# A change to a kernel

A Trainium2 kernel in raw Bass. Each change is traced through the code before it is run; then its result is given, and at the end why.

## The inputs

From the reference program:

~~~python
D_MODEL = 1024
BATCH = 1
SEQ = 512
DEPTH = 1
DEC_BATCH = 8
DEC_SEQ = 4
PAST_LEN = 2048
PAGE_SIZE = 128
HEAD_DIM = 64
HEADS_PER_GROUP = 8
DIL_GROUPS = ((128, 1), (512, 4), (2048, 16))
N_DIL = len(DIL_GROUPS)
N_ATTN_HEADS = N_DIL * HEADS_PER_GROUP
ATTN_WIDTH = N_ATTN_HEADS * HEAD_DIM
ATTN_OUT = HEADS_PER_GROUP * HEAD_DIM
ROT_DIM = HEAD_DIM // 4
ROPE_THETA = 500000.0
QUERY_BLOCK = 128
CONV_WIDTH = D_MODEL
CONV_K = 3
N_EXPERT_GROUPS = 4
EXPERTS_PER_GROUP = 4
TOP_K_IN_GROUP = 2
D_EXPERT = 512
RMS_EPS = 1e-6
IN_COLS = 3 * CONV_WIDTH + 3 * ATTN_WIDTH + 2 * D_MODEL
kernel_name = 'hybrid_conv_dilattn_hmoe_step'
~~~

The reference program's inputs, by name, type and shape:

~~~text
x_prompt: float32 [1, 512, 1024]
x_sample: float32 [8, 4, 1024]
cache_k1: float32 [1, 8, 128, 8, 64]
cache_v1: float32 [1, 8, 128, 8, 64]
cache_k2: float32 [1, 8, 512, 8, 64]
cache_v2: float32 [1, 8, 512, 8, 64]
cache_k3: float32 [1, 8, 2048, 8, 64]
cache_v3: float32 [1, 8, 2048, 8, 64]
state_conv: float32 [1, 8, 2, 1024]
c_prompt: float32 [1, 1024]
c_sample: float32 [8, 1024]
norm1_g: float32 [1, 1024]
norm2_g: float32 [1, 1024]
normf_g: float32 [1024]
w_ada: float32 [1, 1024, 6144]
b_ada: float32 [1, 6144]
w_in: float32 [1, 1024, 9728]
conv_w: float32 [1, 3, 1024]
w_conv_out: float32 [1, 1024, 1024]
w_attn_out: float32 [1, 512, 1024]
w_o: float32 [1, 1024, 1024]
w_rg: float32 [1, 1024, 4]
b_rg: float32 [1, 4]
w_re: float32 [1, 1024, 16]
b_re: float32 [1, 16]
w1: float32 [1, 4, 4, 1024, 512]
w3: float32 [1, 4, 4, 1024, 512]
w2: float32 [1, 4, 4, 512, 1024]
~~~

## The kernel

This version passes the check below. Parts that the changes do not touch are left out, as marked.

~~~python
from contextlib import ExitStack
import concourse.bass as bass
from concourse import mybir
F32 = mybir.dt.float32
F32R = mybir.dt.float32r
BF16 = mybir.dt.bfloat16
U16 = mybir.dt.uint16
I32 = mybir.dt.int32
ALU = mybir.AluOpType
ACT = mybir.ActivationFunctionType
AX = mybir.AxisListType
P = 128
D = 1024
KC = D // P
SEQ = 512
DEC_B, DEC_T = 8, 4
NS = DEC_B * DEC_T
NT = SEQ + NS
HALF = NT // 2
TILES = SEQ // P
HD = 64
HEADS = 8
GROUPS = 3
AC = HEADS * HD // P
WINDOWS = (128, 512, 2048)
SCALE = HD ** -0.5
EPS = 1e-6
NEG = -3.0e38
NE, DE = 16, 512
# ... lines 30 to 41 left out
C_P = 4 * KC
D_P = KC
A0, C0 = B_P, B_P + A_P
D0 = C0 + C_P
N_P = D0 + D_P
RING = 4
# ... lines 48 to 57 stand in the diff
UNITS = TILES
# ... lines 59 to 68 stand in the diff
    prompt_kv = ((k1_p, v1_p), (k2_p, v2_p), (k3_p, v3_p))
# ... lines 70 to 74 left out
    class Region:
        def __init__(self, at):
            self.at = at
        def __call__(self, name, shape, dt=F32):
            n = 2 if dt in (BF16, U16) else 4
            for s in shape[1:]:
                n *= s
            t = nc.alloc_sbuf_tensor_at(name, shape, dt, offset=self.at)
            self.at += -(-n // 32) * 32
            assert self.at <= top, (name, self.at, top)
            return t
    keep = Region(base)
    ident = keep("ident", [P, P])
    small = keep("small", [P, 96])
# ... lines 89 to 95 stand in the diff
    last2 = keep("last2", [P, KC, 2 + 2 * DEC_B])
    stat = keep("stat", [P, 8])
    rstd = keep("rstd", [P, 8])
# ... lines 99 to 101 left out
    adar = Region(yb_at)("adar", [P, RING, 2, BLOCK])
    yb = keep("yb", [P, KC, NT])
    hHi = keep("hHi", [P, KC, NT], F32R)
    hraw = Region(keep.at)("hraw", [P, KC, NT])
    hLo = keep("hLo", [P, KC, NT], F32R)
    wraw = keep("wraw", [P, RING, KC, P])
    whi = keep("whi", [P, RING, KC, P], F32R)
    wlo = keep("wlo", [P, RING, KC, P], F32R)
    c_region = keep.at
    QB = keep("QB", [P, GROUPS, AC, DEC_B, NS])
# ... lines 112 to 139 left out
    nb = r("nb", [P, 2])
# ... lines 141 to 175 left out
    ybHi = Region(toks_at)("ybHi", [P, KC, NT], F32R)
    ybLo = Region(yb_at)("ybLo", [P, KC, NT], F32R)
# ... lines 178 to 189 stand in the diff
    h2_at = r.at
    mixHi = r("mixHi", [P, KC, NT], F32R)
    bcp = r("bcp", [P, KC, P])
    bcs = r("bcs", [P, KC, NS])
    op = r("op", [P, 2, NT])
# ... lines 195 to 232 stand in the diff
    xgT = r("xgT", [P, 2, KC, TS])
# ... lines 234 to 240 left out
    r = Region(h2_at)
    e2Hi = r("e2Hi", [P, FC, D], F32R)
# ... lines 243 to 251 stand in the diff
    yb2 = r("yb2", [P, TILES + 1, D])
    junk3 = r("junk3", [P, D])
    psum = nc.alloc_psum_tensor("psum", [P, 8, 512], F32)
# ... lines 255 to 265 left out
    w1_v = w1[0].rearrange("g e (k p) f -> (g e) p k f", p=P)
    w3_v = w3[0].rearrange("g e (k p) f -> (g e) p k f", p=P)
    w2_v = w2[0].rearrange("g e (k p) f -> (g e) p k f", p=P)
    xp_v = x_prompt[0].rearrange("(n b a) d -> a b n d", b=4, a=TILES)
    yp_v = y_prompt[0].rearrange("(n b a) d -> a b n d", b=4, a=TILES)
    xall_v = x_prompt[0].rearrange("(n b a) d -> b n a d", b=4, a=TILES)
    xs_v = x_sample.rearrange("b q d -> (b q) d")
    ys_v = y_sample.rearrange("b q d -> (b q) d")
    def ada_source(nb, j):
        return wada[:, 2 * j:2 * j + 2, BLOCK * nb:BLOCK * nb + BLOCK]
# ... lines 276 to 294 left out
    SHIFTS = []
# ... lines 296 to 306 left out
        src = caches[0][kv][0, :, DEC_T:].rearrange("b r h d -> b (r h d)")
# ... lines 308 to 348 left out
        c, r_ = divmod(G - SLOTS_B, SLOTS_B)
# ... lines 350 to 353 left out
    with ExitStack() as ctx:
        def sem(name):
            return ctx.enter_context(nc.semaphore(name))
# ... lines 357 to 359 left out
        ada_in = [sem(f"ada_in{k}") for k in range(4)]
# ... lines 361 to 367 left out
        ada_pe = sem("ada_pe")
        ada_ev = sem("ada_ev")
        mrow_done = sem("mrow_done")
        mT_pe = sem("mT_pe")
        sq_done = sem("sq_done")
        ms_done = sem("ms_done")
        sqrt_done = sem("sqrt_done")
# ... lines 375 to 383 left out
        grp = sem("grp")
        bank_free = [sem("bank_free0"), sem("bank_free1")]
# ... lines 386 to 434 left out
        g_lo = sem("g_lo")
        xr_in = sem("xr_in")
        late_in = sem("late_in")
        op_done = sem("op_done")
        opT_pe = sem("opT_pe")
        x2_half = sem("x2_half")
        x2_done = sem("x2_done")
        op_half = sem("op_half")
# ... lines 443 to 455 stand in the diff
        pos_pe = sem("pos_pe")
# ... lines 457 to 462 left out
        e1_in = [sem("e1_in0"), sem("e1_in1")]
        e3_in = [sem("e3_in0"), sem("e3_in1")]
        e2_in = [sem("e2_in0"), sem("e2_in1")]
# ... lines 466 to 505 left out
        def _(sp):
# ... lines 507 to 542 left out
            for m in range(RING, C0):
# ... lines 544 to 546 left out
                if m == RING:
                    sp.wait_ge(ada_pe, len(ADA_FIRST))
# ... lines 549 to 556 stand in the diff
                if m < SHIFTS_AB + RING:
                    dst, src = SHIFTS[m - RING]
                    sp.dma_start(dst, src).then_inc(shift_out, 16)
# ... lines 560 to 583 left out
            with sp.Fori(0, KC - 1) as f:
                for j in range(RING):
                    shift_v3(bass.ds(f, 1), j)
                    sp.wait_ge(lo_done, 4 * f + (C0 + j + 1))
                    src, dst = branch_source(j, bass.ds(f * P + P, P))
                    sp.dma_start(dst, src).then_inc(raw_in[j], 16)
            for m in range(D0, N_P):
# ... lines 591 to 629 stand in the diff
            sp.dma_start(xg[:, 0, :], x_rows[2 * TS:3 * TS, :]).then_inc(xg_in[0], 16)
            with sp.Fori(1, pairs) as jp:
                for q in range(2):
                    e = sp.value_load(tab[0:1, bass.ds(2 * jp + q, 1)], min_val=0, max_val=NE - 1)
                    sp.wait_ge(a_pe, 2 * jp + (q - 1))
                    sp.dma_start(e1[:, q], w1_v[bass.ds(e, 1)].rearrange("e p k f -> (e p) k f")).then_inc(e1_in[q], 16)
# ... lines 636 to 656 left out
        def _(pe):
# ... lines 658 to 666 left out
            def modulation(bank, ring):
                for kk in range(2):
                    for j in range(RING):
                        mm = pe.matmul(psum[NS * j:NS * j + NS, bank, :], cT[:, 2 * j + kk, :], ring[:, j, kk, :],
                                       start=(kk == 0), stop=(kk == 1))
                mm.then_inc(ada_pe, 1)
# ... lines 673 to 698 left out
            for i in range(1, 4):
# ... lines 700 to 712 stand in the diff
                mm.then_inc(grp, 1)
# ... lines 714 to 889 left out
            def mixed_T(f):
                pe.wait_ge(op_done, f + 1)
                if f >= 1:
                    pe.wait_ge(x2_half, f)
                    pe.wait_ge(x2_done, f)
# ... lines 895 to 908 stand in the diff
                    src, rows_n = (bcp, P) if f % 2 else (bcs, NS)
                    for k in range(KC):
# ... lines 911 to 956 stand in the diff
                for s in range(tt + 1):
                    kk = P if s < TILES else NS
                    pe.matmul(psum[0:n, 5, 16 * tt:16 * tt + 16], (ones_b if s < tt else tri_b)[0:kk, 0:n],
                              chosen[0:kk, s, :], start=(s == 0), stop=(s == tt))
            for s in range(TILES + 1):
                kk = P if s < TILES else NS
# ... lines 963 to 976 stand in the diff
            pe.sem_inc(ye_pe, 4)
            pe.sem_inc(xgT_pe, 1)
            def rows_T(slot):
                for k in range(KC):
# ... lines 981 to 987 stand in the diff
                for q in range(2):
# ... lines 989 to 1015 left out
        def _(act):
# ... lines 1017 to 1145 left out
            with act.Fori(0, KC) as f:
                for j in range(RING):
                    split_hi(None, (j + LEAD) % RING, 16 * f + 16 * ((C0 + j + LEAD) // RING + 1), 8 * f + 2 * (C0 + j))
                    for t in range(2):
                        act.wait_ge(grp, 8 * f + (2 * (C0 + j) + t + 1))
# ... lines 1151 to 1153 left out
                            act.wait_ge(g_m1, 2 * f + (t + 3))
# ... lines 1155 to 1180 stand in the diff
            act.activation(rs1[:, 0], rs1[:, 11], ACT.Exp).then_inc(rt_act, 1)
# ... lines 1182 to 1225 left out
        def _(dve):
            local = [0]
            def own(ins):
                local[0] += 1
                ins.then_inc(dve_local, 1)
                dve.wait_ge(dve_local, local[0])
# ... lines 1232 to 1495 left out
            with dve.Fori(0, KC) as f:
                for j in range(RING):
                    split_lo((j + LEAD) % RING, 4 * f + (C0 + j + LEAD + 1))
                    for t in range(2):
# ... lines 1500 to 1502 left out
                        if j == 3:
# ... lines 1504 to 1512 left out
                            dve.tensor_scalar(hi, gmx[:, t, :], 1.0, None, ALU.mult).then_inc(g_hi, 1)
                            dve.wait_ge(g_hi, 2 * f + (t + 1))
                            dve.tensor_tensor(mixLo[:, bass.ds(f, 1), cols].rearrange("p k n -> p (k n)"),
                                              gmx[:, t, :], hi.bitcast(F32), ALU.subtract).then_inc(g_lo, 1)
            own(dve.tensor_scalar(A2[:, :, :], modT[:, 4 * KC:5 * KC, :], 1.0, None, ALU.add))
            own(dve.tensor_tensor(A2[:, :, :], A2[:, :, :], small[:, 56:64].unsqueeze(2).to_broadcast([P, KC, 9]),
                                  ALU.mult))
            def residual(f):
                if f == 0:
                    dve.wait_ge(xr_in, 16 * (4 * TILES + 1))
                dve.wait_ge(opT_pe, f + 1)
                if f == 0:
                    own(dve.memset(sqp[:, :, :], 1.0))
                cols = slice(P * f, P * f + P)
                dve.tensor_tensor(x2[:, 0:TILES, cols], psum[:, 2 + f % 2, :].rearrange("p (a n) -> p a n", n=P),
# ... lines 1528 to 1533 stand in the diff
                f = m - D0
# ... lines 1535 to 1537 left out
                for t in range(2):
# ... lines 1539 to 1542 left out
                    if t == 1:
                        ins.then_inc(op_half, 1)
                        ins = dve.tensor_tensor(op[:, f % 2, SEQ:NT].rearrange("p (b q) -> p b q", q=DEC_T),
# ... lines 1546 to 1557 stand in the diff
                        dve.tensor_copy(bcp[:, :, :], prm[:, :, 0:1].to_broadcast([P, KC, P])).then_inc(bc_done, 1)
                    else:
# ... lines 1560 to 1606 stand in the diff
            first_best(lg[:, :, 0:4], 0, 3, 2, 3, 4)
# ... lines 1608 to 1618 left out
            for r_ in range(2):
                own(dve.tensor_tensor(onehot[:, r_].rearrange("p t (g e) -> p t g e", g=4),
# ... lines 1621 to 1633 stand in the diff
            own(dve.scalar_tensor_tensor(onehot[:, 3], before, float(TS), ends[:, 5].unsqueeze(1).to_broadcast([P, 5, NE]),
                                         ALU.is_ge, ALU.mult))
            own(dve.tensor_tensor(onehot[:, 3], onehot[:, 3], cst[:, 80:80 + NE].unsqueeze(1).to_broadcast([P, 5, NE]),
# ... lines 1637 to 1646 stand in the diff
            own(dve.tensor_reduce(eidf[:, 0:TABLE], cmpt[:, :, :], AX.X, ALU.add))
# ... lines 1648 to 1653 left out
            own(dve.tensor_reduce(eidf[:, 47:48], eidf[:, 32:32 + more], AX.X, ALU.add))
# ... lines 1655 to 1666 stand in the diff
            dve.wait_ge(rt_act, 2)
# ... lines 1668 to 1674 left out
            def rows_T_copy(slot):
                dve.tensor_copy(xgT[:, slot, 0:4, :].rearrange("p k n -> p (k n)"), psum[:, 0, 0:4 * TS])\
                   .then_inc(xgT_ev, 1)
                dve.tensor_copy(xgT[:, slot, 4:8, :].rearrange("p k n -> p (k n)"), psum[:, 1, 0:4 * TS])\
# ... lines 1679 to 1690 stand in the diff
                        cols = slice(512 * n, 512 * n + 512)
                        dve.wait_ge(hi_done, 4 * jp + (N_P + 2 * q + n + 1))
# ... lines 1693 to 1704 left out
                    dve.tensor_tensor(hidLo[:, q].rearrange("p f n -> p (f n)"), h_q, hi.bitcast(F32),
                                      ALU.subtract).then_inc(g_lo, 1)
                    dve.wait_ge(xgT_pe, 2 * jp + (q + 3))
                    rows_T_copy(1 - q)
# ... lines 1709 to 1715 stand in the diff
                if tt <= TILES:
# ... lines 1717 to 1722 left out
                if tt:
                    dve.wait_ge(f_sq, a + 1)
                    dve.tensor_scalar(stat[0:m, a:a + 1], stat[0:m, a:a + 1], 1.0 / D, EPS, ALU.mult, ALU.add)\
                       .then_inc(ms_done, 1)
# ... lines 1727 to 1733 stand in the diff
        @block.gpsimd
        def _(pool):
            pool.memset(zrow[:, :], 0.0).then_inc(zrow_done, 1)
            pool.wait_ge(ada_pe, len(ADA_FIRST))
# ... lines 1738 to 1793 left out
            for g in range(GROUPS):
                for kv, src in enumerate((kn_rows, vn_rows)):
                    dst = sample_kv[g][kv][0, :, WINDOWS[g] - DEC_T:].rearrange("b q h d -> b (q h d)")
                    pool.dma_start(dst, src[g].rearrange("(b q) n -> b (q n)", q=DEC_T)).then_inc(tail_out, 16)
            pool.wait_ge(lt_ev, 2)
            pool.dma_start(conv_p[0, 0], ltok[0:2, :]).then_inc(conv_out, 16)
            pool.dma_start(conv_s[0].rearrange("b r c -> (b r) c"), ltok[2:18, :]).then_inc(conv_out, 16)
# ... lines 1801 to 1810 stand in the diff
            pairs = pool.value_load(tab[0:1, TABLE:TABLE + 1], min_val=NE // 2, max_val=MAX_PAIRS)
# ... lines 1812 to 1814 left out
            for tt in range(TILES + 1):
                n = P if tt < TILES else NS
                for r_, dst in enumerate((ya, yb2)):
# ... lines 1818 to 1824 stand in the diff
                pool.tensor_tensor(x2[0:n, tt, :], x2[0:n, tt, :], tokt[0:n, 0, :], ALU.mult).then_inc(f_y, 1)
# ... lines 1826 to 1833 left out
def _constants():
# ... lines 1835 to 1868 left out
        own = (new // DEC_T)[None, :] == 4 * half + j[:, None]
# ... lines 1870 to 1876 left out
    small[:, 32:32 + TABLE] = np.arange(TABLE) - NE
# ... lines 1878 to 1889 stand in the diff
    import numpy as _np
# ... lines 1891 to 1904 left out
~~~

## The check

Each version is built for the chip and then run in the instruction-level simulator with its race detector on. The run must end, and the outputs must be finite and agree with the reference within bounds. A version can fail by a data race, a semaphore race, a deadlock, NaN or inf, wrong values, a read of memory that it has not written, or a refusal by the build. The simulator fills memory that was never written with NaN and refuses most reads of bytes that still belong to an earlier tile.

## Change 1, to the kernel above

~~~diff
--- before.py
+++ after.py
@@ -48,10 +48,8 @@
 LEAD = 3
 BLOCK = 512
 ADA_FIRST = (0, 2, 1, 3)
-ADA_MID = (4, 5, 6, 7, 8, 9)
-ADA_LAST = (10, 11)
-ADA_LEAD = 2
-ADA_AT = {5 * i + 3: nb for i, nb in enumerate(ADA_MID)}
+ADA_MID = (4, 5, 6, 7, 8, 9, 10, 11)
+ADA_AT = {4 * i + 3: nb for i, nb in enumerate(ADA_MID)}
 SLOTS_B = 2 * 9
 UNIT_SLOTS = 4
 DEC_G0 = 2 * 46
@@ -59,10 +57,12 @@
 KEYS_P = SEQ + 2 * P
 KEYS_S = 2 * SEQ + P + GROUPS * NS
 ROT = 8
+XA_AT = {3: (0,), 4: (1,), 5: (2, 3), 6: (4, 5), 7: (6,)}
+XA_BANK = (7, 5, 6, 0, 1, 7, 5, 6)
 def _build(nc, x_prompt, x_sample, cache_k1, cache_v1, cache_k2, cache_v2, cache_k3, cache_v3,
            state_conv, c_prompt, c_sample, norm1_g, norm2_g, normf_g, w_ada, b_ada, w_in, conv_w,
            w_conv_out, w_attn_out, w_o, w_rg, b_rg, w_re, b_re, w1, w3, w2,
-           k_ident, k_tri, k_sel, k_small, k_ropec, k_ropes, k_maskp, k_masks,
+           k_ident, k_tri, k_small, k_ropec, k_ropes, k_maskp, k_masks,
            y_prompt, y_sample, k1_p, v1_p, k2_p, v2_p, k3_p, v3_p, conv_p,
            k1_s, v1_s, k2_s, v2_s, k3_s, v3_s, conv_s):
     caches = ((cache_k1, cache_v1), (cache_k2, cache_v2), (cache_k3, cache_v3))
@@ -89,7 +89,7 @@
     fold = keep("fold", [P, 32])
     cT = keep("cT", [P, KC, 32])
     stT = keep("stT", [P, KC, 2 * DEC_B])
-    modT = keep("modT", [P, 5 * KC, 9])
+    modT = keep("modT", [P, 6 * KC, 9])
     mrow = keep("mrow", [P, BLOCK])
     A1 = keep("A1", [P, KC, 9])
     A2 = keep("A2", [P, KC, 9])
@@ -178,12 +178,13 @@
     r = Region(c_region)
     mixLo = r("mixLo", [P, KC, NT], F32R)
     x2_at = r.at
+    oHi = r("oHi", [P, AC, NT], F32R)
+    oLo = r("oLo", [P, AC, NT], F32R)
+    assert r.at >= x2_at + TILES * D * 4
     gyc = r("gyc", [P, 2, HALF])
     gsg = r("gsg", [P, 2, HALF])
     gm1 = r("gm1", [P, 2, HALF])
     gmx = r("gmx", [P, 2, HALF])
-    oHi = r("oHi", [P, AC, NT], F32R)
-    oLo = r("oLo", [P, AC, NT], F32R)
     r = Region(x2_at)
     x2 = r("x2", [P, TILES + 1, D])
     tokt = r("tokt", [P, 3, D])
@@ -195,38 +196,40 @@
     assert r.at <= toks_at
     r = Region(toks_at)
     toks = r("toks", [NS, 3, D])
-    wr = r("wr", [P, KC, 20])
+    wr = r("wr", [P, KC, 32])
     tri = r("tri", [P, P])
     tri_b = r("tri_b", [P, P], BF16)
     ones_b = r("ones_b", [P, P], BF16)
     br = r("br", [P, 20])
     cst = r("cst", [P, 96])
-    sel = r("sel", [P, P + NS])
     sqp = r("sqp", [P, TILES + 1, KC])
-    sqj_at = r.at
     sqj = r("sqj", [P, TILES + 1, P], BF16)
-    lgT = Region(sqj_at)("lgT", [20, 2, P])
+    slotf = r("slotf", [P, 2, 5])
+    sloti = r("sloti", [P, 2, 5], I32)
+    cw = r("cw", [P, 2, 5])
+    shx = r("shx", [P, P + NS])
+    brb = r("brb", [P, 2, 20])
     r = Region(h2_at)
     h2 = r("h2", [P, TILES + 1, D])
     lg_at = r.at
     lg = r("lg", [P, 5, 20])
-    rt = r("rt", [P, 24, 5, 4])
+    rt = r("rt", [P, 14, 5, 4])
     rs1 = r("rs1", [P, 12, 5])
     onehot = r("onehot", [P, 4, 5, NE])
     chosen = r("chosen", [P, 5, NE], BF16)
     cmp6 = r("cmp6", [P, NE, COUNT_STEPS])
     ends = r("ends", [P, 7, NE])
+    upto = Region(r.at)("upto", [P, NE, NE])
     cmpt = r("cmpt", [1, TABLE, NE])
     eidf = r("eidf", [1, TABLE + 16])
     tab = r("tab", [1, TABLE + 4], I32)
-    slotf = r("slotf", [P, 2, 5])
-    sloti = r("sloti", [P, 2, 5], I32)
-    cw = r("cw", [P, 2, 5])
     assert r.at <= toks_at
     r = Region(oT_at)
-    e1 = r("e1", [P, 2, KC, DE])
-    e3 = r("e3", [P, 2, KC, DE])
+    e13 = r("e13", [P, 2, 2, KC, DE])
+    e1, e3 = e13[:, :, 0], e13[:, :, 1]
     e2_at = r.at
+    xa = Region(e2_at - (TILES + 1) * D * 4)("xa", [P, TILES + 1, D])
+    lgr = Region(e2_at - NT * 4)("lgr", [P, NT])
     e2 = r("e2", [P, 2, FC, D])
     h2T_at = r.at
     xg = r("xg", [TS, 2, D])
@@ -243,9 +246,7 @@
     hidHi = r("hidHi", [P, FC, TS], F32R)
     assert r.at <= lg_at
     r = Region(h2T_at)
-    h2T = r("h2T", [P, 2, KC, P])
-    gate2 = r("gate2", [P, D])
-    adar2 = r("adar2", [P, RING, 2, BLOCK])
+    xaT = r("xaT", [P, KC, NT])
     assert r.at <= x2_at
     r = Region(oT_at)
     ya = r("ya", [P, TILES + 1, D])
@@ -443,13 +444,18 @@
         bc_done = sem("bc_done")
         bcT_pe = sem("bcT_pe")
         bcT_ev = sem("bcT_ev")
+        wr_pad = sem("wr_pad")
         ss2_done = sem("ss2_done")
         h2_done = sem("h2_done")
-        h2T_pe = sem("h2T_pe")
-        h2T_ev = sem("h2T_ev")
+        xa_done = sem("xa_done")
+        xaT_pe = sem("xaT_pe")
+        xaT_act = sem("xaT_act")
+        xaT_dve = sem("xaT_dve")
+        shw_pe = sem("shw_pe")
+        shw_ev = sem("shw_ev")
+        lr_pe = sem("lr_pe")
+        lr_ev = sem("lr_ev")
         lg_pe = sem("lg_pe")
-        lgT_ev = sem("lgT_ev")
-        lgT_pe = sem("lgT_pe")
         rt_dve = sem("rt_dve")
         rt_act = sem("rt_act")
         oh_done = sem("oh_done")
@@ -549,8 +555,9 @@
                     for j in range(RING):
                         sp.dma_start(adar[:, j], ada_source(ADA_MID[0], j)).then_inc(ada_in[0], 16)
                 for j in range(RING):
-                    if ADA_AT.get(m - ADA_LEAD - j, ADA_MID[0]) != ADA_MID[0]:
-                        nb = ADA_AT[m - ADA_LEAD - j]
+                    lead = 3 + (j + 1) // 2
+                    if ADA_AT.get(m - lead, ADA_MID[0]) != ADA_MID[0]:
+                        nb = ADA_AT[m - lead]
                         if j == 0:
                             sp.wait_ge(ada_pe, nb)
                         sp.dma_start(adar[:, j], ada_source(nb, j)).then_inc(ada_in[0], 16)
@@ -591,39 +598,35 @@
                 sp.wait_ge(lo_done, m - RING + 1)
                 sp.dma_start(wraw[:, m % RING], piece_source(m)).then_inc(raw_in[m % RING], 16)
                 if m == D0 + RING - 1:
+                    sp.wait_ge(grp, 2 * (D0 - 1))
+                    for a in (0, 2):
+                        for b in range(4):
+                            sp.dma_start(x2[32 * b:32 * b + 32, a:a + 2, :], xall_v[b][:, a:a + 2, :]).then_inc(xr_in, 16)
+                if m == N_P - 2:
                     sp.wait_ge(grp, 2 * D0)
                     sp.wait_ge(g_lo, 2 * KC)
-                    for a in range(TILES):
-                        for b in range(4):
-                            sp.dma_start(x2[32 * b:32 * b + 32, a, :], xp_v[a, b]).then_inc(xr_in, 16)
                     sp.dma_start(x2[0:NS, TILES, :], xs_v).then_inc(xr_in, 16)
+                    sp.wait_ge(wr_pad, 1)
+                    sp.dma_start(wr[:, :, 0:4], w_rg[0].rearrange("(k p) n -> p k n", p=P)).then_inc(late_in, 16)
+                    sp.dma_start(wr[:, :, 4:20], w_re[0].rearrange("(k p) n -> p k n", p=P)).then_inc(late_in, 16)
             sp.dma_start(tri[:, :], k_tri).then_inc(late_in, 16)
             sp.dma_start(cst[:, :], k_small).then_inc(late_in, 16)
-            sp.dma_start(sel[:, :], k_sel).then_inc(late_in, 16)
-            sp.dma_start(wr[:, :, 0:4], w_rg[0].rearrange("(k p) n -> p k n", p=P)).then_inc(late_in, 16)
-            sp.dma_start(wr[:, :, 4:20], w_re[0].rearrange("(k p) n -> p k n", p=P)).then_inc(late_in, 16)
             sp.dma_start(br[:, 0:4], b_rg.to_broadcast([P, 4])).then_inc(late_in, 16)
             sp.dma_start(br[:, 4:20], b_re.to_broadcast([P, 16])).then_inc(late_in, 16)
             sp.dma_start(e1[:, 0], w1_v[0]).then_inc(e1_in[0], 16)
             sp.dma_start(e3[:, 0], w3_v[0]).then_inc(e3_in[0], 16)
-            sp.dma_start(e1[:, 1], w1_v[1]).then_inc(e1_in[1], 16)
             for j in range(RING):
                 shift_v3(slice(KC - 1, KC), j)
             sp.wait_ge(grp, 2 * N_P)
-            sp.dma_start(gate2[0:NS, :], b_ada[0:1, 5 * D:6 * D].to_broadcast([NS, D])).then_inc(late_in, 16)
-            for j in range(RING):
-                sp.dma_start(adar2[:, j], ada_source(ADA_LAST[0], j)).then_inc(ada_in[0], 16)
             sp.dma_start(e2[:, 0], w2_v[0]).then_inc(e2_in[0], 16)
+            sp.dma_start(e2[:, 1], w2_v[1]).then_inc(e2_in[1], 16)
+            sp.wait_ge(h2_done, TILES + 1)
+            sp.dma_start(e1[:, 1], w1_v[1]).then_inc(e1_in[1], 16)
             sp.dma_start(e3[:, 1], w3_v[1]).then_inc(e3_in[1], 16)
-            sp.dma_start(e2[:, 1], w2_v[1]).then_inc(e2_in[1], 16)
-            sp.wait_ge(ada_pe, ADA_LAST[0] + 1)
-            for j in range(RING):
-                sp.dma_start(adar2[:, j], ada_source(ADA_LAST[1], j)).then_inc(ada_in[0], 16)
+            sp.dma_start(tokt[:, 0, :], normf_g.rearrange("(a n) -> a n", a=1).to_broadcast([P, D])).then_inc(late_in, 16)
             sp.wait_ge(disp_out, 160)
             sp.dma_start(xg[:, 0, :], x_rows[0:TS, :]).then_inc(xg_in[0], 16)
             sp.dma_start(xg[:, 1, :], x_rows[TS:2 * TS, :]).then_inc(xg_in[1], 16)
-            sp.wait_ge(h2_done, TILES + 1)
-            sp.dma_start(tokt[:, 0, :], normf_g.rearrange("(a n) -> a n", a=1).to_broadcast([P, D])).then_inc(late_in, 16)
             sp.wait_ge(tab_done, 1)
             pairs = sp.value_load(tab[0:1, TABLE:TABLE + 1], min_val=NE // 2, max_val=MAX_PAIRS)
             sp.wait_ge(xgT_pe, 2)
@@ -700,13 +703,15 @@
                 first_modulation(i)
             pe.wait_ge(xT_ev[0], TILES + 1)
             pe.wait_ge(xT_ev[1], TILES + 1)
-            def project(m, slot, xhi, xlo, t, k_n=KC, free=None, fresh=False):
+            def project(m, slot, xhi, xlo, t, k_n=KC, free=None, fresh=False, mixed=False):
                 if free is not None:
                     pe.wait_ge(bank_free[t], free)
                 cols = slice(HALF * t, HALF * t + HALF)
                 for k in range(k_n):
                     if fresh:
                         pe.wait_ge(hlo_done, k + 1)
+                    if mixed:
+                        pe.wait_ge(g_lo, 2 * k + t + 1)
                     for n, (w, x) in enumerate(((whi, xhi), (wlo, xhi), (whi, xlo))):
                         mm = pe.matmul(psum[:, t, 0:HALF], w[:, slot, k, :], x[:, k, cols],
                                        start=(k == 0 and n == 0), stop=(k == k_n - 1 and n == 2))
@@ -895,14 +900,24 @@
                 for a in range(TILES):
                     pe.transpose(psum[:, 2 + f % 2, P * a:P * a + P], op[:, f % 2, P * a:P * a + P], ident[:, :])
                 pe.transpose(psum[0:NS, 4, 0:P], op[:, f % 2, SEQ:NT], ident[:, :]).then_inc(opT_pe, 1)
+            def rows_shift(f):
+                if f == 5:
+                    pe.wait_ge(late_in, 96)
+                    for kk in range(2):
+                        for j in range(RING):
+                            mm = pe.matmul(psum[NS * j:NS * j + NS, 7, 0:9], wr[:, 4 * kk + j, :],
+                                           modT[:, 3 * KC + 4 * kk + j, :], start=(kk == 0), stop=(kk == 1))
+                    mm.then_inc(shw_pe, 1)
+                if f == 6:
+                    pe.wait_ge(shw_ev, 2)
+                    pe.matmul(psum[:, 7, 32:52], shx[:, 0:P], fold[:, 0:20], start=True, stop=True)
+                    pe.matmul(psum[0:NS, 7, 64:84], shx[:, P:P + NS], fold[:, 0:20], start=True, stop=True)\
+                        .then_inc(shw_pe, 1)
             for m in range(D0, N_P):
                 pe.wait_ge(lo_done, m + 1)
-                if m == D0:
-                    pe.wait_ge(g_lo, 2 * KC)
-                for t in range(2):
-                    project(m, m % RING, mixHi, mixLo, t, free=m)
                 f = m - D0
-                if 1 <= f < 5:
+                project(m, m % RING, mixHi, mixLo, 0, free=m, mixed=(m == D0))
+                if 1 <= f < 7:
                     pe.wait_ge(bc_done, f)
                     if f >= 2:
                         pe.wait_ge(bcT_ev, f - 1)
@@ -911,46 +926,54 @@
                         mm = pe.transpose(psum[0:rows_n, 5 + k // 4, P * (k % 4):P * (k % 4) + P], src[:, k, :],
                                           ident[:, :])
                     mm.then_inc(bcT_pe, 1)
+                rows_shift(f)
                 if f >= 1:
                     mixed_T(f - 1)
+                project(m, m % RING, mixHi, mixLo, 1, free=m, mixed=(m == D0))
+            def channels_T(k):
+                pe.wait_ge(xa_done, k + 1)
+                bank = XA_BANK[k]
+                if k == 0:
+                    pe.wait_ge(shw_ev, 4)
+                elif k < 3:
+                    pe.wait_ge(bcT_ev, 6)
+                elif k < 5:
+                    pe.wait_ge(bank_free[bank], N_P)
+                else:
+                    pe.wait_ge(xaT_act, k - 4)
+                for a in range(TILES):
+                    mm = pe.transpose(psum[:, bank, P * a:P * a + P], xa[:, a, P * k:P * k + P], ident[:, :])
+                mm.then_inc(xaT_pe, 1)
+            channels_T(0)
+            channels_T(1)
             mixed_T(KC - 1)
-            def router(tt):
-                n = P if tt < TILES else NS
-                pe.wait_ge(h2T_ev, tt + 1)
-                if tt >= 2:
-                    pe.wait_ge(lgT_ev, tt - 1)
-                for k in range(KC):
-                    mm = pe.matmul(psum[0:20, 5 + tt % 2, 0:n], wr[:, k, :], h2T[:, tt % 2, k, 0:n],
-                                   start=(k == 0), stop=(k == KC - 1))
-                mm.then_inc(lg_pe, 1)
-            def router_T(tt):
-                n = P if tt < TILES else NS
-                pe.wait_ge(lgT_ev, tt + 1)
-                pe.transpose(psum[0:n, 4, 32 * tt:32 * tt + 20], lgT[:, tt % 2, 0:n], ident[0:20, 0:20])\
-                    .then_inc(lgT_pe, 1)
+            for k in range(2, KC):
+                channels_T(k)
             pe.wait_ge(x2_half, KC)
             pe.wait_ge(x2_done, KC)
-            pe.wait_ge(late_in, 128)
+            for k in range(KC):
+                mm = pe.transpose(psum[:, 4, NS * k:NS * k + NS], xa[0:NS, TILES, P * k:P * k + P], ident[0:NS, 0:NS])
+            mm.then_inc(xaT_pe, 1)
+            def router(kk, bank, at, cols):
+                for j in range(RING):
+                    k = 4 * kk + j
+                    mm = pe.matmul(psum[NS * j:NS * j + NS, bank, at:at + cols.stop - cols.start], wr[:, k, :],
+                                   xaT[:, k, cols], start=(kk == 0), stop=(kk == 1))
+                return mm
+            pe.wait_ge(xaT_act, 4)
+            router(0, 3, 0, slice(0, SEQ))
+            pe.wait_ge(xaT_act, 6)
+            pe.wait_ge(xaT_dve, 2)
+            router(1, 3, 0, slice(0, SEQ)).then_inc(lr_pe, 1)
+            pe.wait_ge(xaT_dve, 3)
+            router(0, 4, 256, slice(SEQ, NT))
+            router(1, 4, 256, slice(SEQ, NT)).then_inc(lr_pe, 1)
             for tt in range(TILES + 1):
                 n = P if tt < TILES else NS
-                pe.wait_ge(h2_done, tt + 1)
-                if tt >= 2:
-                    pe.wait_ge(h2T_ev, tt - 1)
-                for k in range(KC):
-                    mm = pe.transpose(psum[:, 2 * (tt % 2) + k // 4, P * (k % 4):P * (k % 4) + n],
-                                      h2[0:n, tt, P * k:P * k + P], ident[0:n, 0:n])
-                mm.then_inc(h2T_pe, 1)
-                if tt >= 1:
-                    router(tt - 1)
-                if tt >= 2:
-                    router_T(tt - 2)
-            router(TILES)
-            router_T(TILES - 1)
-            router_T(TILES)
-            def last_gate_rows(nb):
-                pe.wait_ge(ada_in[0], 64 * (nb - 2))
-                modulation(2 + nb - ADA_LAST[0], adar2)
-            last_gate_rows(ADA_LAST[0])
+                pe.wait_ge(lr_ev, 1 if tt < TILES else 2)
+                mm = pe.matmul(psum[0:n, 2, 32 * tt:32 * tt + 20], lgr[:, P * tt:P * tt + n], fold[:, 0:20],
+                               start=True, stop=True)
+            mm.then_inc(lg_pe, 1)
             pe.wait_ge(oh_done, 1)
             for tt in range(TILES + 1):
                 n = P if tt < TILES else NS
@@ -963,14 +986,6 @@
                 mm = pe.matmul(psum[:, 6, 0:16], ones_b[0:kk, :], chosen[0:kk, s, :],
                                start=(s == 0), stop=(s == TILES))
             mm.then_inc(pos_pe, 1)
-            last_gate_rows(ADA_LAST[1])
-            pe.wait_ge(mrow_done, len(ADA_FIRST) + 3)
-            def last_gate():
-                for banks, cols, rows_n in (((6, 7), slice(0, P), P), ((3, 5), slice(P, P + NS), NS)):
-                    for n in range(2):
-                        mm = pe.matmul(psum[0:rows_n, banks[n], :], sel[:, cols], gate2[:, 512 * n:512 * n + 512],
-                                       start=True, stop=True)
-                    mm.then_inc(bcT_pe, 1)
             pe.wait_ge(tab_done, 1)
             pairs = pe.value_load(tab[0:1, TABLE:TABLE + 1], min_val=NE // 2, max_val=MAX_PAIRS)
             pe.sem_inc(ab_pe, 2)
@@ -981,7 +996,6 @@
                     mm = pe.transpose(psum[:, k // 4, TS * (k % 4):TS * (k % 4) + TS],
                                       xg[:, slot, P * k:P * k + P], ident[0:TS, 0:TS])
                 mm.then_inc(xgT_pe, 1)
-            last_gate()
             pe.wait_ge(xg_in[0], 16)
             rows_T(0)
             with pe.Fori(0, pairs) as jp:
@@ -1155,26 +1169,33 @@
                         act.activation((gsg if j % 2 else gyc)[:, t, :], psum[:, t, 0:HALF],
                                        ACT.Sigmoid if j % 2 else ACT.Copy).then_inc(bank_free[t], 1)
             split_hi_at(D0 + LEAD)
+            def channels(k):
+                act.wait_ge(xaT_pe, k + 1)
+                act.activation(xaT[:, k, 0:SEQ], psum[:, XA_BANK[k], :], ACT.Copy).then_inc(xaT_act, 1)
             for f in range(KC):
                 if D0 + LEAD + 1 + f < N_P:
                     split_hi_at(D0 + LEAD + 1 + f)
+                if f == KC - 1:
+                    act.activation(rstd[:, TILES + 1:8], stat[:, TILES + 1:8], ACT.Sqrt).then_inc(sqrt_done, 1)
+                    for k in range(4):
+                        channels(k)
                 act.wait_ge(x2_half, f + 1)
                 act.wait_ge(x2_done, f + 1)
                 if f:
                     act.wait_ge(ss2_done, (TILES + 1) * f)
-                for tt in range(TILES + 1):
+                for tt in range(TILES + 1 if f < KC - 1 else 3):
                     n = P if tt < TILES else NS
                     act.activation(sqj[0:n, tt, :], x2[0:n, tt, P * f:P * f + P], ACT.Square,
                                    accum_out=sqp[0:n, tt, f:f + 1]).then_inc(ss2_done, 1)
+            channels(5)
+            channels(7)
             act.wait_ge(ms_done, 2)
+            act.wait_ge(sqrt_done, 2)
             act.activation(rstd[:, :], stat[:, :], ACT.Sqrt).then_inc(sqrt_done, 1)
-            for tt in range(TILES + 1):
-                n = P if tt < TILES else NS
-                act.wait_ge(h2T_pe, tt + 1)
-                if tt >= 2:
-                    act.wait_ge(lg_pe, tt - 1)
-                src = psum[:, 2 * (tt % 2):2 * (tt % 2) + 2, :].rearrange("p b (k n) -> p (b k) n", n=P)
-                act.activation(h2T[:, tt % 2, :, 0:n], src[:, :, 0:n], ACT.Copy).then_inc(h2T_ev, 1)
+            act.wait_ge(lr_pe, 1)
+            act.activation(lgr[:, 0:SEQ], psum[:, 3, :], ACT.Copy).then_inc(lr_ev, 1)
+            act.wait_ge(lr_pe, 2)
+            act.activation(lgr[:, SEQ:NT], psum[:, 4, 256:256 + NS], ACT.Copy).then_inc(lr_ev, 1)
             act.wait_ge(rt_dve, 1)
             act.activation(rt[:, 1], rt[:, 0], ACT.Exp).then_inc(rt_act, 1)
             act.wait_ge(rt_dve, 2)
@@ -1528,6 +1549,12 @@
                                   x2[:, 0:TILES, cols], ALU.add).then_inc(x2_half, 1)
                 dve.tensor_tensor(x2[0:NS, TILES, cols], psum[0:NS, 4, 0:P], x2[0:NS, TILES, cols], ALU.add)\
                    .then_inc(x2_done, 1)
+            def scaled(f):
+                cols = slice(P * f, P * f + P)
+                dve.tensor_tensor(xa[:, 0:TILES, cols], x2[:, 0:TILES, cols],
+                                  tokt[:, 0, cols].unsqueeze(1).to_broadcast([P, TILES, P]), ALU.mult)
+                dve.tensor_tensor(xa[0:NS, TILES, cols], x2[0:NS, TILES, cols], toks[:, 0, cols], ALU.mult)\
+                   .then_inc(xa_done, 1)
             for m in range(D0, N_P):
                 if m + LEAD < N_P:
                     split_lo((m + LEAD) % RING, m + LEAD + 1)
@@ -1546,12 +1573,19 @@
                                                 psum[:, t, n:HALF].rearrange("p (b q) -> p b q", q=DEC_T),
                                                 gate[:, 1:9].unsqueeze(2).to_broadcast([P, DEC_B, DEC_T]), ALU.mult)
                     ins.then_inc(bank_free[t], 1)
+                    if t == 0:
+                        if f == 0:
+                            dve.memset(wr[:, :, 20:32], 0.0).then_inc(wr_pad, 1)
+                        if f >= 1:
+                            residual(f - 1)
+                        for n in XA_AT.get(f, ()):
+                            scaled(n)
                 dve.wait_ge(bank_free[0], m + 1)
                 dve.wait_ge(bank_free[1], m + 1)
                 dve.wait_ge(op_half, f + 1)
                 dve.sem_inc(op_done, 1)
-                if f < 4:
-                    prm = (A2[:, :, :], modT[:, 3 * KC:4 * KC, :])[f // 2]
+                if f < 6:
+                    prm = (A2[:, :, :], modT[:, 3 * KC:4 * KC, :], modT[:, 5 * KC:6 * KC, :])[f // 2]
                     if f >= 2:
                         dve.wait_ge(bcT_pe, f - 1)
                     if f % 2 == 0:
@@ -1560,47 +1594,66 @@
                         dve.tensor_copy(bcs[:, :, :].rearrange("p k (b q) -> p k b q", q=DEC_T),
                                         prm[:, :, 1:9].unsqueeze(3).to_broadcast([P, KC, DEC_B, DEC_T]))\
                            .then_inc(bc_done, 1)
-                if 1 <= f < 5:
+                if 1 <= f < 7:
                     dve.wait_ge(bcT_pe, f)
                     rows_n = P if f % 2 else NS
                     dve.tensor_copy((tokt if f % 2 else toks)[:, (f - 1) // 2, :],
                                     psum[0:rows_n, 5:7, :].rearrange("p b n -> p (b n)")).then_inc(bcT_ev, 1)
-                if f >= 1:
-                    residual(f - 1)
+                    dve.wait_ge(bcT_ev, f)
+                if f == 5:
+                    dve.wait_ge(shw_pe, 1)
+                    dve.tensor_copy(shx[:, 0:P], psum[:, 7, 0:1].to_broadcast([P, P])).then_inc(shw_ev, 1)
+                    dve.tensor_copy(shx[:, P:P + NS].rearrange("p (b q) -> p b q", q=DEC_T),
+                                    psum[:, 7, 1:9].unsqueeze(2).to_broadcast([P, DEC_B, DEC_T])).then_inc(shw_ev, 1)
+                if f == 6:
+                    dve.wait_ge(late_in, 96)
+                    dve.wait_ge(shw_pe, 2)
+                    dve.tensor_tensor(brb[:, 0], psum[:, 7, 32:52], br[:, :], ALU.add).then_inc(shw_ev, 1)
+                    dve.tensor_tensor(brb[0:NS, 1], psum[0:NS, 7, 64:84], br[0:NS, :], ALU.add).then_inc(shw_ev, 1)
             residual(KC - 1)
+            dve.wait_ge(x2_half, KC)
+            dve.wait_ge(x2_done, KC)
+            scaled(KC - 1)
+            for n, k in enumerate((4, 6)):
+                dve.wait_ge(xaT_pe, k + 1)
+                dve.tensor_copy(xaT[:, k, 0:SEQ], psum[:, XA_BANK[k], :]).then_inc(xaT_dve, 1)
+            dve.wait_ge(xaT_pe, KC + 1)
+            dve.tensor_copy(xaT[:, :, SEQ:NT], psum[:, 4, 0:NS * KC].rearrange("p (k n) -> p k n", n=NS))\
+               .then_inc(xaT_dve, 1)
+            dve.wait_ge(ss2_done, (TILES + 1) * (KC - 1) + 3)
+            last = slice(P * (KC - 1), P * KC)
+            for tt in range(3, TILES + 1):
+                n = P if tt < TILES else NS
+                own(dve.tensor_tensor_reduce(out=sqj[0:n, tt, :], in0=x2[0:n, tt, last], in1=x2[0:n, tt, last], scale=1.0,
+                                             scalar=0.0, op0=ALU.mult, op1=ALU.add, accum_out=sqp[0:n, tt, KC - 1:KC]))
+            own(dve.tensor_reduce(stat[:, 0:TILES + 1], sqp[:, :, :], AX.X, ALU.add))
+            dve.tensor_scalar(stat[:, :], stat[:, :], 1.0 / D, EPS, ALU.mult, ALU.add).then_inc(ms_done, 1)
             own(dve.memset(ones_b[:, :], 1.0))
             own(dve.memset(lg[:, :, :], 0.0))
-            dve.wait_ge(late_in, 128)
             own(dve.tensor_copy(tri_b[:, :], tri[:, :]))
-            dve.wait_ge(ss2_done, (TILES + 1) * KC)
-            own(dve.tensor_reduce(stat[:, 0:TILES + 1], sqp[:, :, :], AX.X, ALU.add))
-            dve.tensor_scalar(stat[:, :], stat[:, :], 1.0 / D, EPS, ALU.mult, ALU.add).then_inc(ms_done, 1)
-            dve.wait_ge(sqrt_done, 2)
+            own(dve.tensor_tensor(upto[:, :, :], cst[:, 80:80 + NE].unsqueeze(2).to_broadcast([P, NE, NE]),
+                                  cst[:, 80:80 + NE].unsqueeze(1).to_broadcast([P, NE, NE]), ALU.is_ge))
+            dve.wait_ge(sqrt_done, 3)
             own(dve.reciprocal(rstd[:, :], rstd[:, :]))
-            for tt in range(TILES + 1):
+            def normed(tt):
                 n = P if tt < TILES else NS
-                tab_ = tokt if tt < TILES else toks
-                own(dve.scalar_tensor_tensor(h2[0:n, tt, :], x2[0:n, tt, :], rstd[0:n, tt:tt + 1], tab_[0:n, 0, :],
-                                             ALU.mult, ALU.mult))
-                dve.tensor_tensor(h2[0:n, tt, :], h2[0:n, tt, :], tab_[0:n, 1, :], ALU.add).then_inc(h2_done, 1)
-            for tt in range(TILES + 1):
-                n = P if tt < TILES else NS
-                dve.wait_ge(lg_pe, tt + 1)
-                if tt >= 2:
-                    dve.wait_ge(lgT_pe, tt - 1)
-                dve.tensor_copy(lgT[:, tt % 2, 0:n], psum[0:20, 5 + tt % 2, 0:n]).then_inc(lgT_ev, 1)
-            dve.wait_ge(lgT_pe, TILES + 1)
+                dve.scalar_tensor_tensor(h2[0:n, tt, :], xa[0:n, tt, :], rstd[0:n, tt:tt + 1],
+                                         (tokt if tt < TILES else toks)[0:n, 1, :], ALU.mult, ALU.add).then_inc(h2_done, 1)
+            normed(0)
+            dve.wait_ge(lg_pe, 1)
             own(dve.tensor_tensor(lg[:, 0:TILES, :],
-                                  psum[:, 4, 0:32 * TILES].rearrange("p (t n) -> p t n", n=32)[:, :, 0:20],
-                                  br[:, :].unsqueeze(1).to_broadcast([P, TILES, 20]), ALU.add))
-            own(dve.tensor_tensor(lg[0:NS, TILES, :], psum[0:NS, 4, 32 * TILES:32 * TILES + 20], br[0:NS, :], ALU.add))
+                                  psum[:, 2, 0:32 * TILES].rearrange("p (t n) -> p t n", n=32)[:, :, 0:20],
+                                  rstd[:, 0:TILES].unsqueeze(2).to_broadcast([P, TILES, 20]), ALU.mult))
+            own(dve.tensor_tensor(lg[:, 0:TILES, :], lg[:, 0:TILES, :],
+                                  brb[:, 0].unsqueeze(1).to_broadcast([P, TILES, 20]), ALU.add))
+            own(dve.scalar_tensor_tensor(lg[0:NS, TILES, :], psum[0:NS, 2, 32 * TILES:32 * TILES + 20],
+                                         rstd[0:NS, TILES:TILES + 1], brb[0:NS, 1], ALU.mult, ALU.add))
             tok4 = [P, 5, 4]
             rev = cst[:, 0:4].unsqueeze(1).to_broadcast(tok4)
             def first_best(values, diff, best, mark, pick, key):
                 own(dve.tensor_reduce(rs1[:, best], values, AX.X, ALU.max))
                 own(dve.tensor_tensor(rt[:, diff], values, rs1[:, best].unsqueeze(2).to_broadcast(tok4), ALU.subtract))
-                own(dve.tensor_scalar(rt[:, mark], rt[:, diff], 0.0, None, ALU.is_equal))
-                own(dve.tensor_tensor(rt[:, mark], rt[:, mark], rev, ALU.mult))
+                own(dve.scalar_tensor_tensor(rt[:, mark], rt[:, diff], 0.0, rev, ALU.is_equal, ALU.mult))
                 own(dve.tensor_reduce(rs1[:, key], rt[:, mark], AX.X, ALU.max))
                 own(dve.tensor_tensor(rt[:, pick], rt[:, mark], rs1[:, key].unsqueeze(2).to_broadcast(tok4),
                                       ALU.is_equal))
@@ -1621,13 +1674,14 @@
                                       rt[:, 3].unsqueeze(3).to_broadcast(tok16),
                                       rt[:, 8 if r_ == 0 else 13].unsqueeze(2).to_broadcast(tok16), ALU.mult))
             dve.tensor_tensor(chosen[:, :, :], onehot[:, 0], onehot[:, 1], ALU.add).then_inc(oh_done, 1)
+            normed(1)
             dve.wait_ge(pos_pe, 1)
             own(dve.tensor_tensor(cmp6[:, :, :], psum[:, 6, 0:16].unsqueeze(2).to_broadcast([P, NE, COUNT_STEPS]),
                                   cst[:, 8:8 + COUNT_STEPS].unsqueeze(1).to_broadcast([P, NE, COUNT_STEPS]), ALU.is_gt))
             own(dve.tensor_reduce(ends[:, 0], cmp6[:, :, :], AX.X, ALU.add))
-            for n, sh in enumerate((1, 2, 4, 8)):
-                own(dve.tensor_copy(ends[:, n + 1, 0:sh], ends[:, n, 0:sh]))
-                own(dve.tensor_tensor(ends[:, n + 1, sh:NE], ends[:, n, sh:NE], ends[:, n, 0:NE - sh], ALU.add))
+            own(dve.tensor_tensor(upto[:, :, :], upto[:, :, :], ends[:, 0].unsqueeze(1).to_broadcast([P, NE, NE]),
+                                  ALU.mult))
+            own(dve.tensor_reduce(ends[:, 4], upto[:, :, :], AX.X, ALU.add))
             own(dve.tensor_tensor(ends[:, 5], ends[:, 4], ends[:, 0], ALU.subtract))
             own(dve.tensor_tensor(ends[:, 5], ends[:, 5], cst[:, 64:64 + NE], ALU.add))
             before = psum[:, 5, 0:80].rearrange("p (t n) -> p t n", n=16)
@@ -1637,10 +1691,12 @@
                                   ALU.add))
             own(dve.scalar_tensor_tensor(onehot[:, 3], onehot[:, 3], float(TS), before, ALU.mult, ALU.add))
             for r_ in range(2):
-                own(dve.tensor_tensor(onehot[:, 2], onehot[:, r_], onehot[:, 3], ALU.mult))
-                own(dve.tensor_reduce(slotf[:, r_], onehot[:, 2], AX.X, ALU.add))
-                own(dve.tensor_copy(sloti[:, r_], slotf[:, r_]))
+                own(dve.tensor_tensor(onehot[:, r_], onehot[:, r_], onehot[:, 3], ALU.mult))
+            own(dve.tensor_reduce(slotf[:, :, :], onehot[:, 0:2], AX.X, ALU.add))
+            own(dve.tensor_copy(sloti[:, :, :], slotf[:, :, :]))
             dve.sem_inc(slot_done, 1)
+            for tt in range(2, TILES + 1):
+                normed(tt)
             shape = [1, TABLE, NE]
             own(dve.tensor_tensor(cmpt[:, :, :], ends[0:1, 4].unsqueeze(1).to_broadcast(shape),
                                   cst[0:1, 32:32 + TABLE].unsqueeze(2).to_broadcast(shape), ALU.is_le))
@@ -1655,12 +1711,6 @@
             own(dve.tensor_scalar(eidf[:, 47:48], eidf[:, 47:48], float(NE // 2), None, ALU.add))
             own(dve.tensor_copy(tab[:, TABLE:TABLE + 1], eidf[:, 47:48]))
             dve.sem_inc(tab_done, 1)
-            dve.wait_ge(ada_pe, 12)
-            dve.wait_ge(late_in, 128)
-            rows4 = psum[:, 2:4, :].rearrange("p b n -> p (b n)")
-            dve.tensor_tensor(gate2[0:NS, :], rows4[0:NS, :], gate2[0:NS, :], ALU.add).then_inc(mrow_done, 1)
-            dve.tensor_copy(gate2[NS:2 * NS, :], rows4[NS:2 * NS, :]).then_inc(mrow_done, 1)
-            dve.tensor_copy(gate2[2 * NS:P, :], rows4[2 * NS:P, :]).then_inc(mrow_done, 1)
             dve.wait_ge(rt_act, 1)
             own(dve.tensor_reduce(rs1[:, 5], rt[:, 1], AX.X, ALU.add))
             own(dve.reciprocal(rs1[:, 6], rs1[:, 5]))
@@ -1679,12 +1729,7 @@
                    .then_inc(xgT_ev, 1)
             dve.wait_ge(xgT_pe, 2)
             rows_T_copy(0)
-            dve.wait_ge(bcT_pe, 5)
-            dve.tensor_copy(tokt[:, 2, :], psum[:, 6:8, :].rearrange("p b n -> p (b n)")).then_inc(bcT_ev, 1)
-            dve.wait_ge(bcT_pe, 6)
-            for n, bank in enumerate((3, 5)):
-                dve.tensor_copy(toks[:, 2, 512 * n:512 * n + 512], psum[0:NS, bank, :]).then_inc(bcT_ev, 1)
-            dve.wait_ge(bcT_ev, 7)
+            dve.wait_ge(bcT_ev, 6)
             with dve.Fori(0, pairs) as jp:
                 for q in range(2):
                     for n in range(2):
@@ -1709,7 +1754,7 @@
                     dve.wait_ge(ye_pe, 4 * jp + (2 * q + 6))
                     dve.wait_ge(ye_out[q], 16 * jp + 16)
                     dve.tensor_copy(yev[:, q, 512:1024], psum[0:TS, 7, :]).then_inc(ye_ev1, 1)
-            dve.wait_ge(late_in, 144)
+            dve.wait_ge(late_in, 112)
             for tt in range(TILES + 2):
                 a = tt - 1
                 m = P if a < TILES else NS
@@ -1727,7 +1772,7 @@
                 if tt <= TILES:
                     own(dve.tensor_tensor(ya[0:n, tt], ya[0:n, tt], tab_[0:n, 2, :], ALU.mult))
                 if tt:
-                    dve.wait_ge(sqrt_done, a + 3)
+                    dve.wait_ge(sqrt_done, a + 4)
                     dve.reciprocal(rstd[0:m, a:a + 1], rstd[0:m, a:a + 1]).then_inc(rec_done, 1)
                 if tt <= TILES:
                     dve.tensor_tensor(x2[0:n, tt, :], x2[0:n, tt, :], ya[0:n, tt], ALU.add).then_inc(f_mix, 1)
@@ -1801,10 +1846,10 @@
             pool.wait_ge(conv_out, 32)
             pool.wait_ge(xz_out, 16 * ZERO_N)
             pool.wait_ge(slot_done, 1)
-            pool.wait_ge(h2_done, TILES + 1)
             for r_ in range(2):
                 for tt in range(TILES + 1):
                     n = P if tt < TILES else NS
+                    pool.wait_ge(h2_done, tt + 1)
                     pool.indirect_dma_start(x_rows, bass.IndirectOffsetOnAxis(sloti[0:n, r_, tt:tt + 1], 0),
                                             h2[0:n, tt, :], None).then_inc(disp_out, 16)
             pool.wait_ge(tab_done, 1)
@@ -1818,7 +1863,7 @@
                     pool.indirect_dma_start(dst[0:n, tt], None, y_rows,
                                             bass.IndirectOffsetOnAxis(sloti[0:n, r_, tt:tt + 1], 0))\
                         .then_inc(yg_in[tt], 16)
-            pool.wait_ge(late_in, 144)
+            pool.wait_ge(late_in, 112)
             for tt in range(TILES + 1):
                 n = P if tt < TILES else NS
                 pool.wait_ge(xn_done, TILES + 2 + tt)
@@ -1878,12 +1923,8 @@
     small[:, 64:64 + NE] = NE - 1 - np.arange(NE)
     small[:, 80:80 + NE] = np.arange(NE)
     bf = lambda a: (np.ascontiguousarray(a).view(np.uint32) >> 16).astype(np.uint16)
-    sel = np.zeros((P, P + NS), np.float32)
-    for j in range(RING):
-        sel[NS * j, 0:P] = 1
-        sel[NS * j + 1 + np.arange(NS) // DEC_T, P + np.arange(NS)] = 1
     return {
-        "k_ident": np.eye(P, dtype=np.float32), "k_tri": np.triu(np.ones((P, P), np.float32), 1), "k_sel": sel,
+        "k_ident": np.eye(P, dtype=np.float32), "k_tri": np.triu(np.ones((P, P), np.float32), 1),
         "k_small": small, "k_ropec": ropec, "k_ropes": ropes, "k_maskp": bf(maskp), "k_masks": bf(masks),
     }
 def kernel(**inputs):
~~~

### Trace

1. The hunks in order.
   - Constants: `ADA_MID` gains 10 and 11, `ADA_AT` is spaced by 4, `XA_AT` and `XA_BANK` are new, and `k_sel` goes.
   - `modT` grows to 6*KC rows. `oHi`/`oLo` move ahead of `gyc`, with an assert against `x2_at`.
   - The `toks_at` region: `wr` is 32 wide, `sel` and `lgT` go, and `slotf`, `sloti`, `cw`, `shx`, `brb` arrive.
   - The `h2_at` region: `rt` shrinks and `upto` aliases `cmpt`. `e13` holds `e1`/`e3`; `xa` and `lgr` sit below `e2_at`; `xaT` replaces `h2T`, `gate2`, `adar2`.
   - Semaphores: `wr_pad`, `xa_done`, `xaT_*`, `shw_*`, `lr_*` replace `h2T_*` and `lgT_*`.
   - SP: staggered `adar` loads; x2 loads earlier and paired; `wr` loads moved; `late_in` totals changed; `e1`/`e3` slot 1 after `h2_done`.
   - PE: `mixed` waits, `rows_shift`, `channels_T`, a new router; the last gate rows go.
   - ACT: `channels`, `lgr` copies, an extra Sqrt.
   - DVE: `scaled`, residual moved inside t == 0, `normed`, a new prefix sum. Pool: `h2_done` per tile, `late_in` 112.

2. The ADA schedule. Slots are 3, 7, ..., 31, and `lead` is 3, 4, 4, 5 for j = 0..3. For nb = 5 at slot 7, j = 0 goes out at m = 10 after `sp.wait_ge(ada_pe, nb)`, that is, after five modulations (0..4). j = 3 goes out at m = 12, behind a weight wait of `lo_done` 9. DVE splits three pieces ahead, so count 9 does not need the modulation at slot 7. No cycle shows here. The PE call site and its bank are left out.

3. Space in the `toks_at` region: 12288 (`toks`) + 1024 + 512 + 256 + 256 + 96 + 384 + 160 + 1280 + 64 + 64 + 64 + 640 + 160 = 17248 bytes. `ybHi` at the same base takes 8*544*4 = 17408 and already fits. `modT` adds 288 bytes per partition to `keep`, whose total is not visible. In the h2 region `rt` gives back 800 bytes, and `slotf`, `sloti` and `cw` leave it; `upto` needs 1024, laid over `cmpt`. `xaT` takes 17408 where 28672 stood before. The visible sums refuse nothing.

4. Are x2 rows loaded over live `oHi`/`oLo`? `oHi` and `oLo` take 8704 each, 17408 together, and x2 tiles 0..3 take 16384, so those tiles lie inside them. The load waits `sp.wait_ge(grp, 2 * (D0 - 1))`. Two increments per piece make this completion through piece D0-2. D0-1 is j = 3 of the last branch group, whose result goes through Sigmoid as a gate, so its operand should be h; the branch operands themselves are left out. Tile 4 lies partly over `gyc` and waits for `grp` 2*D0 and `g_lo` 2*KC. The order is plausible.

5. The semaphore those loads raise. Before, `for a in range(TILES): for b in range(4)` issued 16 DMAs, plus one for `xs_v`: 17 * 16 = 272. DVE waits in `residual(0)`: `dve.wait_ge(xr_in, 16 * (4 * TILES + 1))`, which is 16 * 17 = 272. That agrees exactly with the old producers, so the left-out lines add nothing the passing code needed.

   After, the loops are `for a in (0, 2): for b in range(4):`, each DMA covering `a:a + 2` and incrementing by 16. That gives 2 * 4 * 16 = 128, and `xs_v` adds 16, for 144.

   Is the wait changed anywhere in the diff? The DVE hunk starting at old line 1528 takes up `residual` only at its later tensor ops, and no other hunk names `xr_in` outside SP. The wait stays at 272 against a total of 144.

6. Does the merged DMA perhaps count more? As the Trainium skill states, a DMA's completion brings its semaphore the specified 16, spread over the engines, however large the transfer is. Covering two tiles per DMA therefore does not double the count.

7. Following that wait by hand. At f = 0 DVE scales bank 0, raises `wr_pad` and finishes the piece. At f = 1, t = 0, it calls `residual(0)` and stops at `xr_in` >= 272. SP meanwhile reaches m = N_P-2 = D0+6 with `lo_done` D0+3. DVE had already split through D0+4 at f = 1, count D0+5, so SP continues, sends `xs_v`, and `xr_in` settles at 144. No later SP instruction touches `xr_in`. DVE never leaves.

8. The other engines behind it. PE at f = 2 calls `mixed_T(1)`, which waits `x2_half` 1 and `x2_done` 1, both raised only inside `residual`. ACT's loop waits `x2_half` 1 at f = 0. SP ends up at `sp.wait_ge(h2_done, TILES + 1)` or earlier. Nothing breaks the stall, which depends on counts alone.

9. `late_in`. Two `wr` loads, `tri`, `cst` and two `br` loads make 96, and the `normf_g` load makes 112. The waits are 96 in `rows_shift(5)` and DVE f = 6, and 112 at the tail on DVE and Pool. They agree. `wr` columns 20..31 are zeroed before `wr_pad`, and the DMAs write the other 20, so the 32-column router operand is fully written.

10. `bcT`. Producers run at f = 1..6, six in all, and `dve.wait_ge(bcT_ev, 6)` matches. For `sqrt_done`, the early ACT call plus the norm call leave 3 where 2 stood, if one earlier increment precedes; the tail wait moved from a+3 to a+4 accordingly.

11. The new overlays. `xa` spans e2_at-20480 to e2_at. `lgr` spans e2_at-2176 to e2_at. `xa[:, 4, :]` is the last 4096 bytes of `xa`, so `lgr` covers its elements 480..1023. ACT writes `lgr[:, 0:SEQ]` on all partitions after `lr_pe` 1, and `normed(TILES)` later reads `xa[0:NS, 4, :]`. PE's transposes of those rows come earlier, but DVE's read comes after `lg_pe`, hence after the overwrite. The sample rows of `h2` would take router data, a second fault whose effect is wrong values or a refused read. It lies after `residual`, so execution never gets there.

12. `e1[:, 1]` and `e3[:, 1]` occupy the second 32768 bytes of `e13`. `xa` lies over part of that, and SP loads them only after `h2_done` 5, which follows DVE's last `xa` read. That ordering holds.

13. Weighing. The `xr_in` shortfall, 144 against 272, is met on every schedule at DVE's f = 1. The `lgr` overlay is real but unreachable. No earlier race is visible: the early x2 load is ordered by `grp`, and the ADA staggering by `ada_pe`. The forecast is that DVE waits for ever in `residual(0)`, with PE and ACT stuck behind it, reported as a deadlock.

Verdict before the run: it deadlocks (chance of passing: 3 in 100).

### Result

The version deadlocked.

~~~text
DeadlockException: Deadlock detected!
simulate(): machine quiescent with 5 timeline(s) still parked — deadlock:
  The program has branches, so an instruction said to be still to come may never run.
  Core 0: DVE is stuck at I-9189 (EventSemaphore, just before kernel.py:1546): xr_in (Sem190) is 144 and must be >= 272. Everything found on this core that adds to it has run; SP I-576 (DMACopy, kernel.py:608) is the last in program order.
  Core 0: SP is stuck at I-593 (DMACopy, kernel.py:621): grp (Sem134) is 189 and must be >= 200. PE I-5897 (Matmult, kernel.py:716) would add 1, but comes 38 instructions after I-5856, where PE is stuck; 10 more instructions would add to it.
  Core 0: PL is stuck at I-10134 (EventSemaphore, just before kernel.py:1853): slot_done (Sem216) is 0 and must be >= 1. DVE I-9446 (EventSemaphore, just before kernel.py:1640) would add 1, but comes 155 instructions after I-9189, where DVE is stuck.
  Core 0: ACT is stuck at I-7488 (EventSemaphore, just before kernel.py:1188): x2_half (Sem194) is 0 and must be >= 1. DVE I-9192 (TensorTensor, kernel.py:1548) would add 1, but comes 2 instructions after I-9189, where DVE is stuck; 7 more instructions would add to it.
  Core 0: PE is stuck at I-5856 (EventSemaphore, just before kernel.py:926): bc_done (Sem197) is 1 and must be >= 2. DVE I-9201 (TensorCopy, kernel.py:1594) would add 1, but comes 8 instructions after I-9189, where DVE is stuck; 4 more instructions would add to it.
~~~

## Trying a fix

Steps 5 and 7 found this: the message's `xr_in` at 144 is nine DMAs of 16, the 272 is the old seventeen. The repair counts the nine. Step 11's `lgr` over `xa` needs its own bytes, and `scaled` needs waits for the `residual` writes it reads.

~~~diff
--- before.py
+++ after.py
@@ -230,5 +230,4 @@
     e2_at = r.at
     xa = Region(e2_at - (TILES + 1) * D * 4)("xa", [P, TILES + 1, D])
-    lgr = Region(e2_at - NT * 4)("lgr", [P, NT])
     e2 = r("e2", [P, 2, FC, D])
     h2T_at = r.at
@@ -248,4 +247,5 @@
     r = Region(h2T_at)
     xaT = r("xaT", [P, KC, NT])
+    lgr = r("lgr", [P, NT])
     assert r.at <= x2_at
     r = Region(oT_at)
@@ -1541,5 +1541,5 @@
             def residual(f):
                 if f == 0:
-                    dve.wait_ge(xr_in, 16 * (4 * TILES + 1))
+                    dve.wait_ge(xr_in, 16 * (2 * TILES + 1))
                 dve.wait_ge(opT_pe, f + 1)
                 if f == 0:
@@ -1551,4 +1551,6 @@
                    .then_inc(x2_done, 1)
             def scaled(f):
+                dve.wait_ge(x2_half, f + 1)
+                dve.wait_ge(x2_done, f + 1)
                 cols = slice(P * f, P * f + P)
                 dve.tensor_tensor(xa[:, 0:TILES, cols], x2[:, 0:TILES, cols],
~~~

The wait now equals 16 * 9 = 144. `lgr` follows `xaT`: 17408 + 2176 = 19584 bytes, where 28672 fitted before, so sample rows of `xa` survive until `normed(TILES)`. The waits in `scaled` count increments DVE has already issued, so they cannot deadlock. The remaining risk is a fault hidden behind the stall, in the new router's banks or in overlays that rest on left-out lines. Chance of passing: 77 in 100.

The patched version passed the check.

The run confirms the count: with 144 the stall is gone, and `lgr` behind `xaT` passes with the rest. It does not prove the `lgr` move or the waits in `scaled` needed, since neither was tested alone, and the patched version was not run on a chip. The patch cures the fault. Inside the piece loop the new waits can hold DVE only before `scaled(5)` and `scaled(6)`. For each other `scaled(f)` there, the `opT_pe` count that DVE has waited for already follows the increments it asks for. The two waits printed before `scaled(KC - 1)` now stand twice.

## Why change 1 failed

The deciding rule is the code's own arithmetic: a wait for at least a count passes only if its producers can reach that count. In the starting kernel sixteen prompt loads and one sample load gave just the number waited for, so the same line held there. A chip would hang as well (not run): the Trainium skill's page "Debugging Trainium Hangs" names an unsatisfiable semaphore wait as a cause.

The trace in hindsight. The forecast was right, and steps 5 to 7 decided it. Step 8 is false in "PE at f = 2 calls `mixed_T(1)`": PE stops before that call, at `pe.wait_ge(bc_done, f)` with 1 against 2, and `grp` 189 = 2 * 94 + 1 fits a stop after the first half of f = 2. Its "or earlier" for SP left open what the message settles: the wait for `grp` 2 * N_P = 200.

Step 11's overlay lay behind the stall, so the failing run never reached it; the patched version moves `lgr` behind `xaT`, clear of `xa`. The trace did not remark that `scaled` reads what `residual` has just written with no wait between them: `scaled(5)` at f = 6, with only `scaled(4)` between, and `scaled(6)` at f = 7. No run tested that alone. Step 10's `sqrt_done` and step 4's operands rested on left-out lines.

To carry over. When a change adds, removes, merges or splits DMAs or other instructions that raise a semaphore, recount the increments and compare the new total with every wait on that semaphore, including waits in lines the diff does not touch.
